# A change to a kernel

A Trainium2 kernel in raw Bass. Each change is traced through the code before it is run; then its result is given, and at the end why.

## The inputs

From the reference program:

~~~python
D_MODEL = 1024
BATCH = 1
SEQ = 1024
DEPTH = 2
CHUNK = 64
N_EVEN = (DEPTH + 1) // 2
N_ODD = DEPTH // 2
RMS_EPS = 1e-6
RWKV_WIDTH = D_MODEL // 2
RWKV_HEAD_DIM = 64
RWKV_HEADS = RWKV_WIDTH // RWKV_HEAD_DIM
RWKV_DECAY_RANK = 64
RWKV_A_RANK = 64
RWKV_GATE_RANK = 128
RWKV_COLS = 3 * RWKV_WIDTH + RWKV_DECAY_RANK + RWKV_A_RANK + RWKV_GATE_RANK
RWKV_GN_EPS = 64e-5
LRU_WIDTH = D_MODEL // 2
LRU_BLOCKS = 8
LRU_BLOCK_DIM = LRU_WIDTH // LRU_BLOCKS
CONV_WIDTH = 4
LRU_C = 8.0
LRU_COLS = 2 * LRU_WIDTH
AB_COLS = RWKV_COLS + LRU_COLS
AB_MIX_WIDTH = RWKV_WIDTH + LRU_WIDTH
HGRN_WIDTH = D_MODEL
HGRN_EXPAND = 128
HGRN_HEADS = HGRN_WIDTH // HGRN_EXPAND
HGRN_COLS = 4 * HGRN_WIDTH
N_GROUPS = 4
EXPERTS_PER_GROUP = 8
N_EXPERTS = N_GROUPS * EXPERTS_PER_GROUP
TOP_K = 2
EXPERT_FF = 512
ROUTE_BLOCK = 128
kernel_name = "hybrid_rwkv7_rglru_hgrn2_hmoe"
~~~

The reference program's inputs, by name, type and shape:

~~~text
x: float32 [1, 1024, 1024]
norm_mix: float32 [2, 1024]
norm_ffn: float32 [2, 1024]
norm_final: float32 [1024]
ab_w_in: float32 [1, 1024, 2816]
rw_mu: float32 [1, 1792]
rw_w0: float32 [1, 512]
rw_w2: float32 [1, 64, 512]
rw_a0: float32 [1, 512]
rw_a2: float32 [1, 64, 512]
rw_g2: float32 [1, 128, 512]
rw_k_k: float32 [1, 512]
rw_k_a: float32 [1, 512]
rw_r_k: float32 [1, 8, 64]
rw_ln_w: float32 [1, 512]
rw_ln_b: float32 [1, 512]
lru_conv_w: float32 [1, 4, 512]
lru_conv_b: float32 [1, 512]
lru_w_a: float32 [1, 8, 64, 64]
lru_b_a: float32 [1, 512]
lru_w_x: float32 [1, 8, 64, 64]
lru_b_x: float32 [1, 512]
lru_lambda: float32 [1, 512]
ab_w_out: float32 [1, 1024, 1024]
c_w_in: float32 [1, 1024, 4096]
c_lower_bound: float32 [2, 1024]
c_norm_w: float32 [1, 1024]
c_w_out: float32 [1, 1024, 1024]
moe_w_group: float32 [2, 1024, 4]
moe_b_group: float32 [2, 4]
moe_w_expert: float32 [2, 1024, 32]
moe_b_expert: float32 [2, 32]
moe_w_gate: float32 [2, 32, 1024, 512]
moe_w_up: float32 [2, 32, 1024, 512]
moe_w_down: float32 [2, 32, 512, 1024]
~~~

## The kernel

This version passes the check below. Parts that the changes do not touch are left out, as marked.

~~~python
from contextlib import ExitStack, contextmanager
import concourse.bass as bass
from concourse import mybir
F32 = mybir.dt.float32
F32R = mybir.dt.float32r
I32 = mybir.dt.int32
U32 = mybir.dt.uint32
ALU = mybir.AluOpType
ACT = mybir.ActivationFunctionType
AX = mybir.AxisListType
P = 128
D = 1024
S = 1024
KT = D // P
TT = S // P
HALF = 512
NH = S // HALF
EPS = 1e-6
W_RW = D // 2
NPAIR = W_RW // P
HD = 64
GN_EPS = 64e-5
AB_COLS = 3 * W_RW + 64 + 64 + 128 + D
AB_TILES = AB_COLS // P
T_R, T_GATE, T_K, T_V, T_WA, T_G, T_XB = 0, 4, 8, 12, 16, 17, 18
RW_TILES = AB_TILES - 8
NCH = S // HD
# ... lines 28 to 34 left out
def take(eng, sem, n=1):
    eng.wait_ge(sem, n)
    eng.sem_inc(sem, -n)
class Chain:
    def __init__(self, eng, sem):
        self.eng, self.sem, self.n = eng, sem, 0
    def __call__(self, ins):
        self.n += 1
        ins.then_inc(self.sem, 1)
        self.eng.wait_ge(self.sem, self.n)
@contextmanager
def phase(nc, c):
    with ExitStack() as ctx:
        sems, tag = [], nc.next_id()
        def sem(name, by_pool_dma=False):
            if by_pool_dma:
                return c.ctx.enter_context(nc.semaphore(f"{name}_{tag}"))
            s = ctx.enter_context(nc.semaphore(name))
            sems.append(s)
            return s
        def sb(name, shape, dt=F32):
            return ctx.enter_context(nc.sbuf_tensor(f"{name}_{tag}", shape, dt))
        yield sem, sb
        with nc.Block() as block:
            @block.gpsimd
            def _(pool):
                for s in sems:
                    pool.sem_clear(s)
def bcast(ap, axis, n):
    ap = ap.unsqueeze(axis)
    shape = list(ap.shape)
    shape[axis] = n
    return ap.to_broadcast(shape)
# ... lines 68 to 70 left out
def mix_in(nc, c, a, proj, h_T, h_low, b):
# ... lines 72 to 74 left out
    ab, bb = b.ab, b.bb
# ... lines 76 to 78 left out
    SLOT = [T_XB, T_XB + 1, T_WA, T_GATE, T_GATE + 1, T_XB + 2, T_XB + 3, T_GATE + 2, T_GATE + 3,
# ... lines 80 to 87 left out
    with phase(nc, c) as (sem, sb):
        x_in = [sem(f"x_in{t}") for t in range(TT)]
        made, gain_in, squared, var_ready, std_ready, hn_ready, turned, h_high_done, h_low_done, order = (
# ... lines 91 to 122 left out
        ps = c.ps
        flat = lambda ap: ap.rearrange("p h n -> p (h n)")
        chunked = lambda ap: ap.rearrange("p (n q) -> p n q", q=HD)
        bank = lambda i: 2 * (i % 2)
        b_za = lambda j: 4
        with nc.Block() as block:
            @block.sync
            def _(sp):
# ... lines 131 to 161 left out
            def _(pool):
# ... lines 163 to 179 left out
                for p in (0, HD):
# ... lines 181 to 183 left out
                    low = c.lower_1[p:p + HD, :].rearrange("p (n h) -> p n h", h=2)
                    keep(low, [[-2, 32], [-1000, 2]], -1, 1)
                    keep(low, [[2, 32], [0, 2]], 1, -1)
                    for i, w in enumerate(LEVELS):
                        up = c.upper[p:p + HD, i, :].rearrange("p (n h q) -> p n h q", h=2, q=w)
# ... lines 189 to 194 left out
            def _(pe):
                def turn(t):
# ... lines 197 to 203 left out
                def project(i, h):
# ... lines 205 to 210 left out
                    tok = slice(h * HALF, (h + 1) * HALF)
# ... lines 212 to 228 left out
                def decay_rate(j):
# ... lines 230 to 235 left out
                    for h in range(NH):
                        tok = slice(h * HALF, (h + 1) * HALF)
# ... lines 238 to 281 left out
            def _(act):
# ... lines 283 to 288 left out
                def high(t):
                    act.wait_ge(turned, t + 1)
                    bk = 4 + 2 * (t % 2)
# ... lines 292 to 297 left out
                def evac(i):
                    act.wait_ge(summed, i + 1)
                    into, src = proj[:, SLOT[i], :], flat(ps[:, bank(i):bank(i) + 2, :])
# ... lines 301 to 342 left out
                def wa_ready():
                    act.wait_ge(mixed, 1)
                    act.activation(proj[0:HD, T_WA, :], proj[0:HD, T_WA, :], ACT.Tanh).then_inc(wa_tanh, 1)
                def decay_rate(j):
                    act.wait_ge(za_summed, j + 1)
                    act.activation(ab[:, j, :], flat(ps[:, 4:6, :]), ACT.Sigmoid, bias=w0[:, j:j + 1]).then_inc(z_done, 1)
                    act.activation(bb[:, j, :], flat(ps[:, 6:8, :]), ACT.Sigmoid, bias=a0[:, j:j + 1]).then_inc(a_done, 1)
# ... lines 350 to 355 left out
                def key_factor(j):
                    act.wait_ge(kk_summed, j + 1)
                    act.wait_ge(a_done, j + 1)
                    act.activation(B4[j], bb[:, j, :], ACT.Identity, scale=k_a[:, j:j + 1], bias=k_a1[:, j:j + 1]).then_inc(mod_done, 1)
# ... lines 360 to 367 left out
                def exps(js):
                    for j in js:
                        act.wait_ge(first_ready, j + 1)
                        act.activation(ab[:, j, :], ab[:, j, :], ACT.Exp, scale=-RATE).then_inc(b3_done, 1)
# ... lines 372 to 388 left out
                for i in range(N):
# ... lines 390 to 424 left out
                    if i == 14:
                        act.wait_ge(mixed, mixed_by[G])
                        act.activation(proj[:, T_G, :], proj[:, T_G, :], ACT.Sigmoid).then_inc(g_done, 1)
# ... lines 428 to 435 left out
            def _(dve):
# ... lines 437 to 440 left out
                def rows(t):
                    dve.wait_ge(std_ready, t + 1)
                    ch(dve.reciprocal(rstd[:, t:t + 1], std[:, t:t + 1]))
                    dve.scalar_tensor_tensor(out=hn[:, t, :], in0=c.res[:, t, :], scalar=rstd[:, t:t + 1], in1=gb,
                                             op0=ALU.mult, op1=ALU.mult).then_inc(hn_ready, 1)
                def low(t):
                    dve.wait_ge(h_high_done, t + 1)
                    bk, tok = 4 + 2 * (t % 2), slice(t * P, (t + 1) * P)
                    dve.tensor_tensor(h_low[:, :, tok], ps[:, bk:bk + 2, :].rearrange("p b (k n) -> p (b k) n", k=4),
                                      h_T[:, :, tok].bitcast(F32), ALU.subtract).then_inc(h_low_done, 1)
# ... lines 451 to 453 left out
                def shift(i):
                    dve.wait_ge(copied, i + 1)
                    into, src = proj[:, SLOT[i], 1:S], flat(ps[:, bank(i):bank(i) + 2, :])[:, 0:S - 1]
# ... lines 457 to 478 left out
                def conv(j):
# ... lines 480 to 483 left out
                    for d in range(1, 4):
                        ins = dve.scalar_tensor_tensor(out=xc[j][:, d:S], in0=xb[:, j, 0:S - d], scalar=cw[:, 3 - d, j:j + 1],
# ... lines 486 to 488 left out
                        else:
                            ins.then_inc(conv_done, 1)
# ... lines 491 to 505 left out
                def decay_sums(js):
# ... lines 507 to 511 left out
                    pair, two = proj[:, T_V + j0:T_V + j0 + 2, :].rearrange("p j (n q) -> p j n q", q=HD), slice(j0, j0 + 2)
                    dve.tensor_copy(mid[:, two], pair[:, :, :, HD // 2 - 1]).then_inc(order, 1)
# ... lines 514 to 517 left out
                    for j in js:
                        ch(dve.tensor_tensor(chunked(B2[j]), chunked(B2[j]), bcast(mid[:, j, :], 2, HD), ALU.subtract))
                        dve.tensor_tensor(ab[:, j, :], B2[j], ab[:, j, :], ALU.subtract).then_inc(first_ready, 1)
                def key_maxima(js):
                    for j in js:
# ... lines 523 to 525 left out
                        bk = 4 + 2 * (j % 2)
                        dve.tensor_scalar(B4[j], flat(ps[:, bk:bk + 2, :]), 1e-24, None, ALU.max).then_inc(kk_max, 1)
                def key_parts(js):
                    for j in js:
                        dve.wait_ge(kk_root, j + 1)
                        ch(dve.tensor_tensor(kk[:, j, :], kk[:, j, :], B4[j], ALU.mult))
                        dve.sem_inc(kk_done_v, 1)
                        ch(dve.tensor_tensor(bb[:, j, :], bb[:, j, :], kk[:, j, :], ALU.mult))
                    for j in js:
                        dve.wait_ge(b3_done, j + 1)
                        dve.scalar_tensor_tensor(out=ab[:, j, :], in0=kk[:, j, :], scalar=-1.0, in1=ab[:, j, :], op0=ALU.mult, op1=ALU.mult)
                        dve.wait_ge(b4_done, j + 1)
                        dve.tensor_tensor(bb[:, j, :], bb[:, j, :], B4[j], ALU.mult)
# ... lines 539 to 544 left out
                for t in range(TT):
                    mean_square(t)
                    if t:
                        low(t - 1)
                    rows(t)
# ... lines 550 to 553 left out
                low(TT - 1)
# ... lines 555 to 571 left out
                    if i == 7:
                        conv(3)
                    if i == 10:
                        power((2, 3))
                    if i == 11:
                        recur((2, 3))
                    if i == 12:
                        decay_sums((0, 1))
                        decay_sums((2, 3))
                    if i == 13:
                        key_maxima((0, 1))
                        key_parts((0, 1))
                    if i == 15:
                        key_maxima((2, 3))
                        key_parts((2, 3))
                    if R0 <= i < V0:
                        queries(i - R0)
def rwkv_chunks(nc, c, proj, b):
    r, k, v = (proj[:, t:t + 4, :] for t in (T_R, T_K, T_V))
    ab, bb = b.ab, b.bb
    y = ab
    NI = 2 * NPAIR
    NTURN = NCH // 2
# ... lines 595 to 858 stand in the diff
    flat = lambda t: t.rearrange("p j s -> p (j s)")
    with phase(nc, c) as (sem, sb):
        names = ("order", "mean_summed", "centred", "squared", "bonus_in", "bonus_summed", "bonus_done", "var_summed",
                 "var_ready", "rstd_done", "ln_done", "g_summed")
        s = {n: sem(n) for n in names}
        bonus, sq, g2 = sb("bonus", [P, NPAIR, S]), sb("squares", [P, NPAIR, S]), sb("g2", [P, W_RW])
        g2_in = sem("g2_in")
        ps = c.ps
        psf = ps[:].rearrange("p b n -> p (b n)")
        with nc.Block() as block:
            @block.sync
            def _(sp):
                sp.dma_start(g2[:], a["rw_g2"][0]).then_inc(g2_in, 16)
            @block.tensor
            def _(pe):
                def head_sums(src, done):
                    for j in range(4):
                        for h in range(NH):
                            last = pe.matmul(ps[:, 2 * j + h, :], c.head_ones[:], src[:, j, h * HALF:(h + 1) * HALF], start=True, stop=True)
                    last.then_inc(s[done], 1)
                head_sums(y, "mean_summed")
                pe.wait_ge(s["bonus_in"], 1)
# ... lines 881 to 887 left out
                for j in range(4):
                    for h in range(NH):
                        last = pe.matmul(ps[:, 2 * j + h, :], g2[:, j * P:(j + 1) * P], proj[:, T_G, h * HALF:(h + 1) * HALF],
                                         start=True, stop=True)
                last.then_inc(s["g_summed"], 1)
            @block.scalar
            def _(act):
                act.wait_ge(s["centred"], 1)
                act.activation(flat(sq[:]), flat(y), ACT.Square).then_inc(s["squared"], 1)
                act.wait_ge(s["var_ready"], 1)
                act.activation(flat(sq[:]), flat(sq[:]), ACT.Ln).then_inc(s["ln_done"], 1)
                act.wait_ge(s["ln_done"], 1)
                act.activation(flat(sq[:]), flat(sq[:]), ACT.Exp, scale=-0.5).then_inc(s["rstd_done"], 1)
            @block.vector
            def _(dve):
                ch = Chain(dve, s["order"])
# ... lines 904 to 906 left out
                dve.sem_inc(s["bonus_in"], 1)
# ... lines 908 to 916 left out
                for j in range(4):
                    dve.tensor_scalar(y[:, j, :], y[:, j, :], b.ln_w[:, j:j + 1], b.ln_b[:, j:j + 1], ALU.mult, ALU.add).then_inc(s["order"], 1)
                ch.n += 4
                dve.wait_ge(s["order"], ch.n)
# ... lines 921 to 923 left out
def moe(nc, c, a, layer, y, w_out, next_gain, fetch=None, h_high=None, h_low=None, out=None):
    gain = a["norm_ffn"][layer]
    last_norm = h_high is None
# ... lines 927 to 932 left out
    with phase(nc, c) as (sem, sb):
# ... lines 934 to 944 left out
        order, summed, group_shift, group_exp, pair_shift, pair_exp, picked, ranked, spread, placed, tables = (
            sem(n) for n in ("order", "summed", "group_shift", "group_exp", "pair_shift", "pair_exp", "picked", "ranked",
# ... lines 947 to 951 left out
        g_done, u_done, silu_ready, hid_ready = sem("g_done"), sem("u_done"), sem("silu_ready"), sem("hid_ready")
        hid_turned, hh_made, hh_ready, hl_ready = sem("hid_turned"), sem("hh_made"), sem("hh_ready"), sem("hl_ready")
        d_done, order_a, order_p, used = sem("d_done"), sem("order_a"), sem("order_p"), sem("used")
        ps = c.ps
# ... lines 956 to 986 left out
        xg = sb("x_rows", [P, D])[:]
# ... lines 988 to 1001 left out
        sel, both, incl, rank, far, rsel = (at[n] for n in ("sel", "sel_both", "counts", "rank", "far", "rank_sel"))
# ... lines 1003 to 1007 left out
        B_P, B_TR, B_L, B_R, B_S, B_T = 0, 5, 4, 5, 6, 7
# ... lines 1009 to 1014 left out
        with nc.Block() as block:
            @block.sync
            def _(sp):
                def expert(b):
                    return sp.value_load(block_expert[0:1, bass.ds(b, 1)], min_val=0, max_val=NE - 1)
                def split_done():
                    take(sp, low_made)
                    sp.sem_inc(w_ready, 1)
                def load(e, pieces, fresh=False):
                    for p in pieces:
# ... lines 1025 to 1027 left out
                        src = w[e if isinstance(e, slice) else bass.ds(e, 1), k0 * P:(k0 + kn) * P].rearrange("e (p k) f -> p (e k) f", k=kn)
                        sp.dma_start(raw[:, p, :].rearrange("p (k f) -> p k f", k=kn), src).then_inc(raw_in[p], 16)
# ... lines 1030 to 1038 left out
                for t in range(TT):
                    sp.wait_ge(hn_ready, t + 1)
                    sp.dma_start(c.rows[t * P:(t + 1) * P, :], hn[:, t % 2, :]).then_inc(rows_in[t % 2], 16)
# ... lines 1042 to 1080 left out
            def _(pool):
# ... lines 1082 to 1104 left out
                def gathered(arrival, landed):
                    pool.wait_ge(arrival, landed)
                    pool.sem_inc(x_ready, 1)
# ... lines 1108 to 1132 left out
            def _(act):
# ... lines 1134 to 1173 left out
                def y_out():
                    take(act, d_done)
                    take(act, y_free)
                    act.copy(yb.rearrange("p (b n) -> p b n", b=2), ps[:, B_Y:B_Y + 2, :]).then_inc(y_ready, 1)
                def step(q, first=False, last=False):
                    if not last:
                        high(range(0, 2))
                        x_high(1 - q)
                        high(range(2, GU))
                    silu()
                    if last:
                        take(act, w_free, 2 * GU)
                    else:
                        high(range(GU, 2 * GU))
                    high(down_p, fresh=first)
                    if not first:
                        y_out()
                    hidden_high()
# ... lines 1192 to 1242 left out
            def _(pe):
                def project(t, h):
# ... lines 1245 to 1249 left out
                    for ys, wp in ((xh, wo_h), (xh, wo_l), (xl, wo_h)):
                        for k in range(KT):
                            ins = pe.matmul(ps[:, B_P + 2 * (t % 2) + h, :], ys[:, t % 2, k, :], wp[:, k, h * HALF:(h + 1) * HALF],
# ... lines 1253 to 1263 left out
                def turn_rows(t):
                    pe.wait_ge(hn_ready, t + 1)
                    if t:
                        pe.wait_ge(copied_a, t)
                        pe.wait_ge(copied_v, t)
                    for h in range(2):
                        for k in range(4):
                            last = pe.transpose(ps[:, B_TR + h, k * P:(k + 1) * P],
                                                hn[:, t % 2, (4 * h + k) * P:(4 * h + k + 1) * P], c.ident[:])
                        last.then_inc(turned, 1)
# ... lines 1274 to 1288 left out
                def triple(bank, high, low, w_h, w_l, first, final, before=None):
                    ins = pe.matmul(ps[:, bank, :], high, w_h, start=first, stop=False)
# ... lines 1291 to 1320 left out
                def step(q, first=False, last=False):
                    take(pe, xh_ready)
                    take(pe, xl_ready)
                    gate_or_up(B_G, 0, q)
                    if not last:
                        turn_x(before=g_done)
                    gate_or_up(B_U, GU, q, before=g_done if last else None)
                    if first:
                        pe.drain().then_inc(u_done, 1)
                    else:
                        down(before=u_done)
                    turn_hidden(before=None if first else d_done)
# ... lines 1333 to 1372 left out
            def _(dve):
# ... lines 1374 to 1388 left out
                def rows(t):
                    dve.wait_ge(std_ready, t + 1)
                    ch(dve.reciprocal(rstd[:, t:t + 1], std[:, t:t + 1]))
                    dve.scalar_tensor_tensor(out=hn[:, t % 2, :], in0=c.res[:, t, :], scalar=rstd[:, t:t + 1], in1=gb,
                                             op0=ALU.mult, op1=ALU.mult).then_inc(hn_ready, 1)
# ... lines 1394 to 1421 left out
                def step(q, last=False):
                    if not last:
                        low(range(0, 2))
                        x_low(1 - q)
                        low(range(2, 2 * GU))
                    hidden()
                    low(down_p)
                    hidden_low()
# ... lines 1430 to 1582 left out
        ps = c.ps
# ... lines 1584 to 1605 left out
            def _(pool):
                assert make_masks(pool) == n_masks
            @block.sync
            def _(sp):
                ORDER = (1, 0, 2, 3)
                sp.dma_start(wt[:], w_t[:, :, ORDER[0] * D:ORDER[0] * D + P]).then_inc(w_in, 16)
                for t, v in ((l0, lower_bound[0]), (l1, lower_bound[1]), (nw, norm_w)):
                    sp.dma_start(t[:], column(v)).then_inc(s["par_in"], 16)
                for m in range(1, 4):
                    take(sp, low_made)
                    sp.sem_inc(w_ready, 1)
                    sp.dma_start(wt[:], w_t[:, :, ORDER[m] * D:ORDER[m] * D + P]).then_inc(w_in, 16)
                with sp.Fori(1, HEADS) as h:
                    for m in range(4):
                        take(sp, low_made)
                        sp.sem_inc(w_ready, 1)
                        c0 = ORDER[m] * D
                        sp.dma_start(wt[:], w_t[:, :, bass.ds(h * P + c0, P)]).then_inc(w_in, 16)
                take(sp, low_made)
                sp.sem_inc(w_ready, 1)
                sp.wait_ge(s["par_in"], 48)
# ... lines 1627 to 1715 left out
                def link(ins):
                    ins.then_inc(s["order_a"], 1)
                    take(act, s["order_a"])
# ... lines 1719 to 1802 left out
                def link(ins):
                    ins.then_inc(s["order"], 1)
                    take(dve, s["order"])
# ... lines 1806 to 1852 left out
                    dve.tensor_tensor(v[:, :, 0:hw], v[:, :, 0:hw], kv[:, :, 0:hw], ALU.mult).then_inc(s["order"], 1)
# ... lines 1854 to 1897 left out
                    dve.sem_inc(s["s_ready"], 1)
# ... lines 1899 to 1932 left out
def trunk(nc, a, out):
    c = Chip()
    with ExitStack() as ctx:
        def sb(name, shape, dt=F32):
            return ctx.enter_context(nc.sbuf_tensor(name, shape, dt))
# ... lines 1938 to 1944 left out
        c.ps = ctx.enter_context(nc.psum_tensor("ps", [P, 8, HALF], F32))
        c.rows = nc.dram_tensor("h_rows", [S, D], F32).ap()
        c.ys = nc.dram_tensor("expert_rows", [2 * S, D], F32).ap()
        with nc.sbuf_tensor("proj", [P, AB_TILES, S], F32) as proj, nc.sbuf_tensor("head_ones", [P, P], F32) as c.head_ones, ExitStack() as mix:
            def mb(name, shape):
                return mix.enter_context(nc.sbuf_tensor(name, shape, F32))
# ... lines 1951 to 1958 left out
            with nc.sbuf_tensor("h_high", [P, KT, S], F32R) as h_T, nc.sbuf_tensor("h_low", [P, KT, S], F32R) as h_low:
# ... lines 1960 to 1966 left out
        with nc.sbuf_tensor("hgrn_y_h", [P, 3 * KT, S], F32):
# ... lines 1968 to 1990 left out
~~~

## The check

Each version is built for the chip and then run in the instruction-level simulator with its race detector on. The run must end, and the outputs must be finite and agree with the reference within bounds. A version can fail by a data race, a semaphore race, a deadlock, NaN or inf, wrong values, a read of memory that it has not written, or a refusal by the build. The simulator fills memory that was never written with NaN and refuses most reads of bytes that still belong to an earlier tile.

## Change 1, to the kernel above

~~~diff
--- before.py
+++ after.py
@@ -595,264 +595,309 @@
     NLV = len(LEVELS) - 1
     W = NPAIR * HD
     with phase(nc, c) as (sem, sb):
-        names = ("staged", "turned_done", "tok_ready", "lt_done", "mt_done", "x_first", "t1_done", "t1_copied",
-                 "dx_done", "x_next", "s_ready", "u_done", "u_copied", "sa_done", "sa_copied", "ds_done", "y_done",
-                 "order", "order_a")
-        s = {n: sem(n) for n in names}
-        AR = sb("stage_ar", [P, 2, 2, NPAIR, 2, HD])
-        tok = sb("row_major", [P, 2, 3, NI, HD])
-        XT = sb("x_inv_t", [P, 2, NI, HD])
-        spare = proj[:, T_XB:T_XB + 4, :].rearrange("p t s -> p (t s)")
-        cut = lambda ap, m: ap.rearrange("p (m i n) -> p m i n", m=m, i=NI)
-        LO = cut(spare[:, 0:NLV * NI * HD], NLV)
-        RB = [sb("masked_rb", [P, NI, HD])[:], cut(spare[:, NLV * NI * HD:6 * NI * HD], 1)[:, 0]]
-        MK = [cut(spare[:, 6 * NI * HD:], 2), cut(sb("masked_k", [P, 2 * NI * HD])[:], 2)]
-        BS, KS, VS = (sb(n, [P, 2, NPAIR, HD]) for n in ("stage_b", "stage_k", "stage_v"))
-        X, T1 = sb("x_inv", [P, NI, HD]), sb("t1", [P, NI, HD])
+        rows_done, tok_ready, lt_done, lt_out, low_out, mt_done, mt_out = (
+            sem(n) for n in ("rows_done", "tok_ready", "lt_done", "lt_out", "low_out", "mt_done", "mt_out"))
+        x_first, lo_done, masks_done, mk_done, order = (sem(n) for n in ("x_first", "lo_done", "masks_done", "mk_done", "order"))
+        t1_done, t1_copied, dx_done, x_next = (sem(n) for n in ("t1_done", "t1_copied", "dx_done", "x_next"))
+        s_ready, u_done, u_copied, sa_done, sa_copied, ds_done, y_done, y_copied = (
+            sem(n) for n in ("s_ready", "u_done", "u_copied", "sa_done", "sa_copied", "ds_done", "y_done", "y_copied"))
+        tok = sb("row_major", [P, 3, 3, NI, HD])
+        XT, X = sb("x_inv_t", [P, 3, NI, HD]), sb("x_inv", [P, 2, NI, HD])
+        LO, T1 = sb("low_levels", [P, NLV, NI, HD]), sb("t1", [P, NI, HD])
+        MK, RB = sb("masked_k", [P, 2, 2, NI, HD]), sb("masked_rb", [P, 2, NI, HD])
+        LT, LW, MT = sb("gram_b", [P, 2, NI, 2, HD]), sb("gram_low", [P, NI, HD]), sb("gram_k", [P, 2, NI, 2, HD])
         U, SA = (sb(n, [P, 2, NPAIR, HD]) for n in ("u_rows", "sa_rows"))
         SS = sb("state", [P, 2, NPAIR, HD])
         sn = sb("state_sum", [P, NPAIR, HD])
         ps = c.ps
         eye = [c.ident[p:p + HD, p:p + HD] for p in (0, HD)]
-        items = [(ci, j) for ci in range(2) for j in range(NPAIR)]
+        halves = ((0, slice(0, HD)), (1, slice(HD, P)))
         rows_of = lambda ap: ap.rearrange("p k (i m n) -> p (k i) m n", m=2, n=HD)
-        mt_rk, lt_rb = rows_of(ps[:, 0:2, :]), rows_of(ps[:, 3:5, :])
-        low = ps[:, 5, :].rearrange("p (i n) -> p i n", n=HD)
-        B_TOK, B_T1, B_DX = (0, 1, 2), (2, 5), (3, 4)
+        gram = rows_of(ps[:, 0:2, :])
+        low = ps[:, 2, :].rearrange("p (i n) -> p i n", n=HD)
+        ROWS = ((k, 2, 2), (v, 0, 0), (bb, 1, 1))
+        t1_at = lambda g: ps[:, 3, g * W:(g + 1) * W]
+        dx_at = lambda g, m: ps[:, 4 + g, m * W:(m + 1) * W]
         o_y, o_sa, o_ds, o_u = ps[:, 6, 0:W], ps[:, 6, W:2 * W], ps[:, 7, 0:W], ps[:, 7, W:2 * W]
-        chunk_items = lambda t, g: t[:, g * NPAIR:(g + 1) * NPAIR, :]
-        def halves():
-            return ((0, slice(0, HD)), (1, slice(HD, P)))
+        of_group = lambda t, g: t[:, g * NPAIR:(g + 1) * NPAIR, :].rearrange("p i n -> p (i n)")
         def js(j):
             return slice(j * HD, (j + 1) * HD)
+        def chunk(f, ci):
+            return slice(f * P + ci * HD, f * P + (ci + 1) * HD)
         with nc.Block() as block:
+            @block.tensor
+            def _(pe):
+                def rows(f, m):
+                    src, bk, _ = ROWS[m]
+                    if f:
+                        pe.wait_ge(low_out if m == 0 else mt_out, f)
+                    for n in range(NI):
+                        ci, j = divmod(n, NPAIR)
+                        for h, q in halves:
+                            last = pe.matmul(ps[q, bk, js(n)], src[q, j, chunk(f, ci)], eye[h], start=True, stop=True)
+                    last.then_inc(rows_done, 1)
+                def gram_b(f, ci):
+                    pe.wait_ge(tok_ready, 3 * f + 2 + ci)
+                    tk = chunk(f, ci)
+                    for j in range(NPAIR):
+                        n = ci * NPAIR + j
+                        for mv, to in ((ab, gram[:, n, 0, :]), (r, gram[:, n, 1, :])):
+                            for h, q in halves:
+                                pe.matmul(to[q], bb[q, j, tk], mv[q, j, tk], start=True, stop=True)
+                        for h, q in halves:
+                            last = pe.matmul(low[q, n], ab[q, j, tk], bb[q, j, tk], start=True, stop=True)
+                    last.then_inc(lt_done, 1)
+                def gram_k(f):
+                    pe.wait_ge(lt_out, 2 * f + 2)
+                    for n in range(NI):
+                        ci, j = divmod(n, NPAIR)
+                        tk = chunk(f, ci)
+                        for m, mv in ((0, ab), (1, r)):
+                            for h, q in halves:
+                                last = pe.matmul(gram[q, n, m, :], k[q, j, tk], mv[q, j, tk], start=True, stop=True)
+                    last.then_inc(mt_done, 1)
+                def t1(f, lv):
+                    pe.wait_ge(lo_done, NLV * f + lv + 1)
+                    if lv == 0:
+                        pe.wait_ge(x_first, f + 1)
+                    for g in range(2):
+                        if lv:
+                            pe.wait_ge(x_next, 2 * (NLV * f + lv) - 1 + g)
+                        for j in range(NPAIR):
+                            for h, q in halves:
+                                n = g * NPAIR + j
+                                last = pe.matmul(t1_at(g)[q, js(j)], LO[q, lv, n, :], X[q, f % 2, n, :], start=True, stop=True)
+                        last.then_inc(t1_done, 1)
+                def dx(f, lv):
+                    for g in range(2):
+                        pe.wait_ge(t1_copied, 2 * (NLV * f + lv) + g + 1)
+                        for j in range(NPAIR):
+                            for h, q in halves:
+                                n = g * NPAIR + j
+                                if lv < NLV - 1:
+                                    pe.matmul(dx_at(g, 0)[q, js(j)], XT[q, f % 3, n, :], T1[q, n, :], start=True, stop=True)
+                                last = pe.matmul(dx_at(g, 1)[q, js(j)], T1[q, n, :], XT[q, f % 3, n, :], start=True, stop=True)
+                        last.then_inc(dx_done, 1)
+                def u(f, ci):
+                    pe.wait_ge(s_ready, 2 * f + ci + 1)
+                    pe.wait_ge(mk_done, f + 1)
+                    for j in range(NPAIR):
+                        n = ci * NPAIR + j
+                        for h, q in halves:
+                            pe.matmul(o_u[q, js(j)], MK[q, f % 2, 0, n, :], tok[q, f % 3, 0, n, :], start=True, stop=False)
+                            last = pe.matmul(o_u[q, js(j)], ab[q, j, chunk(f, ci)], SS[q, ci, j, :], start=False, stop=True)
+                    last.then_inc(u_done, 1)
+                def sa(f, ci):
+                    pe.wait_ge(u_copied, 2 * f + ci + 1)
+                    pe.wait_ge(x_next, 2 * NLV * (f + 1) - 1 + ci)
+                    for j in range(NPAIR):
+                        for h, q in halves:
+                            last = pe.matmul(o_sa[q, js(j)], XT[q, f % 3, ci * NPAIR + j, :], U[q, ci, j, :], start=True, stop=True)
+                    last.then_inc(sa_done, 1)
+                def ds(f, ci):
+                    pe.wait_ge(sa_copied, 2 * f + ci + 1)
+                    for j in range(NPAIR):
+                        n = ci * NPAIR + j
+                        for h, q in halves:
+                            pe.matmul(o_ds[q, js(j)], tok[q, f % 3, 1, n, :], SA[q, ci, j, :], start=True, stop=False)
+                            last = pe.matmul(o_ds[q, js(j)], tok[q, f % 3, 2, n, :], tok[q, f % 3, 0, n, :], start=False, stop=True)
+                    last.then_inc(ds_done, 1)
+                def y_rows(f, ci):
+                    pe.wait_ge(sa_copied, 2 * f + ci + 1)
+                    if f or ci:
+                        pe.wait_ge(y_copied, 2 * f + ci)
+                    for j in range(NPAIR):
+                        n = ci * NPAIR + j
+                        for h, q in halves:
+                            pe.matmul(o_y[q, js(j)], SS[q, ci, j, :], r[q, j, chunk(f, ci)], start=True, stop=False)
+                            pe.matmul(o_y[q, js(j)], SA[q, ci, j, :], RB[q, f % 2, n, :], start=False, stop=False)
+                            last = pe.matmul(o_y[q, js(j)], tok[q, f % 3, 0, n, :], MK[q, f % 2, 1, n, :], start=False, stop=True)
+                    last.then_inc(y_done, 1)
+                for m in range(3):
+                    rows(0, m)
+                gram_b(0, 0)
+                gram_b(0, 1)
+                gram_k(0)
+                for f in range(NTURN):
+                    nxt, seq = f + 1 < NTURN, f > 0
+                    t1(f, 0)
+                    if seq:
+                        u(f - 1, 0)
+                    if nxt:
+                        rows(f + 1, 0)
+                    dx(f, 0)
+                    if nxt:
+                        rows(f + 1, 1)
+                        rows(f + 1, 2)
+                    t1(f, 1)
+                    if seq:
+                        sa(f - 1, 0)
+                    dx(f, 1)
+                    if nxt:
+                        gram_b(f + 1, 0)
+                    t1(f, 2)
+                    if seq:
+                        ds(f - 1, 0)
+                    dx(f, 2)
+                    if nxt:
+                        gram_b(f + 1, 1)
+                    t1(f, 3)
+                    if seq:
+                        u(f - 1, 1)
+                    dx(f, 3)
+                    if seq:
+                        y_rows(f - 1, 0)
+                    t1(f, 4)
+                    if seq:
+                        sa(f - 1, 1)
+                    if nxt:
+                        gram_k(f + 1)
+                    dx(f, 4)
+                    if seq:
+                        ds(f - 1, 1)
+                        y_rows(f - 1, 1)
+                f = NTURN - 1
+                for ci in range(2):
+                    u(f, ci)
+                    sa(f, ci)
+                    if ci == 0:
+                        ds(f, ci)
+                    y_rows(f, ci)
             @block.scalar
             def _(act):
-                def link(ins):
-                    ins.then_inc(s["order_a"], 1)
-                    take(act, s["order_a"])
-                def stage(turn, f, part):
-                    pairs = [(ab, AR[:, f, :, :, 0, :]), (r, AR[:, f, :, :, 1, :]), (bb, BS), (k, KS), (v, VS)]
-                    copies = [(src, dst, ci) for src, dst in pairs for ci in range(2)]
-                    for src, dst, ci in copies[part::3]:
-                        link(act.copy(dst[:, ci], src[:, :, bass.ds(turn * P + ci * HD, HD)]))
-                    if part == 2:
-                        act.sem_inc(s["staged"], 1)
-                def rows_out(f):
-                    take(act, s["turned_done"])
-                    for m in range(3):
-                        link(act.copy(tok[:, f, m].rearrange("p i n -> p (i n)"), ps[:, B_TOK[m], :]))
-                    act.sem_inc(s["tok_ready"], 1)
-                def t1_out():
+                def tok_out(f, m):
+                    act.wait_ge(rows_done, 3 * f + m + 1)
+                    act.copy(tok[:, f % 3, ROWS[m][2]].rearrange("p i n -> p (i n)"), ps[:, ROWS[m][1], :]).then_inc(tok_ready, 1)
+                def gram_out(f, ci):
+                    act.wait_ge(lt_done, 2 * f + ci + 1)
+                    if f >= 2:
+                        act.wait_ge(masks_done, f - 1)
+                    act.copy(LT[:, f % 2, ci * NPAIR:(ci + 1) * NPAIR].rearrange("p i m n -> p (i m n)"), ps[:, ci, :]).then_inc(lt_out, 1)
+                def low_copy(f):
+                    act.wait_ge(lt_done, 2 * f + 2)
+                    if f:
+                        act.wait_ge(x_first, f)
+                    act.copy(LW[:].rearrange("p i n -> p (i n)"), ps[:, 2, :]).then_inc(low_out, 1)
+                def gram_k_out(f):
+                    act.wait_ge(mt_done, f + 1)
+                    if f >= 2:
+                        act.wait_ge(mk_done, f - 1)
+                    act.copy(MT[:, f % 2].rearrange("p i m n -> p (i m n)"), ps[:, 0:2, :].rearrange("p b n -> p (b n)")).then_inc(mt_out, 1)
+                def t1_out(f, lv):
                     for g in range(2):
-                        take(act, s["t1_done"])
-                        act.copy(chunk_items(T1, g).rearrange("p i n -> p (i n)"), ps[:, B_T1[g], 0:W]).then_inc(s["t1_copied"], 1)
-                def u_out(ci):
-                    take(act, s["u_done"])
-                    act.copy(U[:, ci].rearrange("p j n -> p (j n)"), o_u).then_inc(s["u_copied"], 1)
-                def sa_out(ci):
-                    take(act, s["sa_done"])
-                    act.copy(SA[:, ci].rearrange("p j n -> p (j n)"), o_sa).then_inc(s["sa_copied"], 1)
-                def y_out(turn, ci):
-                    take(act, s["y_done"])
-                    link(act.copy(y[:, :, bass.ds(turn * P + ci * HD, HD)], o_y.rearrange("p (j n) -> p j n", j=NPAIR)))
-                def step(f, behind=None, ahead=None, front=True):
-                    seq = behind is not None
-                    if front:
-                        rows_out(f)
+                        act.wait_ge(t1_done, 2 * (NLV * f + lv) + g + 1)
+                        act.copy(of_group(T1, g), t1_at(g)).then_inc(t1_copied, 1)
+                def u_out(f, ci):
+                    act.wait_ge(u_done, 2 * f + ci + 1)
+                    act.copy(U[:, ci].rearrange("p j n -> p (j n)"), o_u).then_inc(u_copied, 1)
+                def sa_out(f, ci):
+                    act.wait_ge(sa_done, 2 * f + ci + 1)
+                    act.copy(SA[:, ci].rearrange("p j n -> p (j n)"), o_sa).then_inc(sa_copied, 1)
+                def y_out(f, ci):
+                    act.wait_ge(y_done, 2 * f + ci + 1)
+                    act.copy(y[:, :, chunk(f, ci)], o_y.rearrange("p (j n) -> p j n", j=NPAIR)).then_inc(y_copied, 1)
+                for m in range(3):
+                    tok_out(0, m)
+                gram_out(0, 0)
+                low_copy(0)
+                gram_out(0, 1)
+                gram_k_out(0)
+                for f in range(NTURN):
+                    nxt, seq = f + 1 < NTURN, f > 0
+                    t1_out(f, 0)
                     if seq:
-                        u_out(0)
-                        sa_out(0)
-                        y_out(behind, 0)
-                    if front:
-                        t1_out()
+                        u_out(f - 1, 0)
+                    if nxt:
+                        tok_out(f + 1, 0)
+                        tok_out(f + 1, 1)
+                    t1_out(f, 1)
+                    if nxt:
+                        tok_out(f + 1, 2)
                     if seq:
-                        u_out(1)
-                        sa_out(1)
-                    if front:
-                        t1_out()
+                        sa_out(f - 1, 0)
+                    t1_out(f, 2)
+                    if nxt:
+                        gram_out(f + 1, 0)
+                    t1_out(f, 3)
+                    if nxt:
+                        low_copy(f + 1)
                     if seq:
-                        y_out(behind, 1)
-                    if front:
-                        for part in range(NLV - 2):
-                            t1_out()
-                            if ahead is not None:
-                                stage(ahead, 1 - f, part)
-                for part in range(3):
-                    stage(0, 0, part)
-                step(0, ahead=1)
-                with act.Fori(0, NTURN // 2 - 1) as i:
-                    step(1, behind=2 * i, ahead=2 * i + 2)
-                    step(0, behind=2 * i + 1, ahead=2 * i + 3)
-                step(1, behind=NTURN - 2)
-                step(0, behind=NTURN - 1, front=False)
-            @block.tensor
-            def _(pe):
-                def turn_rows():
-                    take(pe, s["staged"])
-                    for m, src in enumerate((VS, BS, KS)):
-                        for n, (ci, j) in enumerate(items):
-                            for h, q in halves():
-                                last = pe.matmul(ps[q, B_TOK[m], js(n)], src[q, ci, j, :], eye[h], start=True, stop=True)
-                    last.then_inc(s["turned_done"], 1)
-                def gram_b(f):
-                    for n, (ci, j) in enumerate(items):
-                        for h, q in halves():
-                            pe.matmul(lt_rb[q, n].rearrange("p m n -> p (m n)"), BS[q, ci, j, :],
-                                      AR[q, f, ci, j].rearrange("p m n -> p (m n)"), start=True, stop=True)
-                            last = pe.matmul(low[q, n], AR[q, f, ci, j, 0, :], BS[q, ci, j, :], start=True, stop=True)
-                    last.then_inc(s["lt_done"], 1)
-                def gram_k(f):
-                    take(pe, s["tok_ready"])
-                    for n, (ci, j) in enumerate(items):
-                        for h, q in halves():
-                            last = pe.matmul(mt_rk[q, n].rearrange("p m n -> p (m n)"), KS[q, ci, j, :],
-                                             AR[q, f, ci, j].rearrange("p m n -> p (m n)"), start=True, stop=True)
-                    last.then_inc(s["mt_done"], 1)
-                def t1(lv):
-                    if lv == 0:
-                        take(pe, s["x_first"])
-                    for g in range(2):
-                        if lv:
-                            take(pe, s["x_next"])
-                        for j in range(NPAIR):
-                            for h, q in halves():
-                                n = g * NPAIR + j
-                                last = pe.matmul(ps[q, B_T1[g], js(j)], LO[q, lv, n, :], X[q, n, :], start=True, stop=True)
-                        last.then_inc(s["t1_done"], 1)
-                def dx(lv, f):
-                    for g in range(2):
-                        take(pe, s["t1_copied"])
-                        for j in range(NPAIR):
-                            for h, q in halves():
-                                n = g * NPAIR + j
-                                if lv < NLV - 1:
-                                    pe.matmul(ps[q, B_DX[g], js(j)], XT[q, f, n, :], T1[q, n, :], start=True, stop=True)
-                                last = pe.matmul(ps[q, B_DX[g], js(NPAIR + j)], T1[q, n, :], XT[q, f, n, :], start=True, stop=True)
-                        last.then_inc(s["dx_done"], 1)
-                def u(f, ci):
-                    take(pe, s["s_ready"])
-                    for j in range(NPAIR):
-                        n = ci * NPAIR + j
-                        for h, q in halves():
-                            pe.matmul(o_u[q, js(j)], MK[f][q, 0, n, :], tok[q, f, 0, n, :], start=True, stop=False)
-                            last = pe.matmul(o_u[q, js(j)], AR[q, f, ci, j, 0, :], SS[q, ci, j, :], start=False, stop=True)
-                    last.then_inc(s["u_done"], 1)
-                def sa(f, ci):
-                    take(pe, s["u_copied"])
-                    for j in range(NPAIR):
-                        for h, q in halves():
-                            last = pe.matmul(o_sa[q, js(j)], XT[q, f, ci * NPAIR + j, :], U[q, ci, j, :], start=True, stop=True)
-                    last.then_inc(s["sa_done"], 1)
-                def ds_y(f, ci):
-                    take(pe, s["sa_copied"])
-                    for j in range(NPAIR):
-                        n = ci * NPAIR + j
-                        for h, q in halves():
-                            pe.matmul(o_ds[q, js(j)], tok[q, f, 1, n, :], SA[q, ci, j, :], start=True, stop=False)
-                            last = pe.matmul(o_ds[q, js(j)], tok[q, f, 2, n, :], tok[q, f, 0, n, :], start=False, stop=True)
-                    last.then_inc(s["ds_done"], 1)
-                    for j in range(NPAIR):
-                        n = ci * NPAIR + j
-                        for h, q in halves():
-                            pe.matmul(o_y[q, js(j)], SS[q, ci, j, :], AR[q, f, ci, j, 1, :], start=True, stop=False)
-                            pe.matmul(o_y[q, js(j)], SA[q, ci, j, :], RB[f][q, n, :], start=False, stop=False)
-                            last = pe.matmul(o_y[q, js(j)], tok[q, f, 0, n, :], MK[f][q, 1, n, :], start=False, stop=True)
-                    last.then_inc(s["y_done"], 1)
-                def step(f, seq=True, front=True):
-                    g = 1 - f
-                    if front:
-                        turn_rows()
+                        u_out(f - 1, 1)
+                    if nxt:
+                        gram_out(f + 1, 1)
+                    t1_out(f, 4)
                     if seq:
-                        u(g, 0)
-                        take(pe, s["x_next"], 2)
-                    if front:
-                        gram_b(f)
+                        y_out(f - 1, 0)
+                        sa_out(f - 1, 1)
+                    if nxt:
+                        gram_k_out(f + 1)
                     if seq:
-                        sa(g, 0)
-                    if front:
-                        gram_k(f)
-                    if seq:
-                        ds_y(g, 0)
-                    if front:
-                        t1(0)
-                    if seq:
-                        u(g, 1)
-                    if front:
-                        dx(0, f)
-                    if seq:
-                        sa(g, 1)
-                    if front:
-                        t1(1)
-                    if seq:
-                        ds_y(g, 1)
-                    if front:
-                        dx(1, f)
-                        for lv in range(2, NLV):
-                            t1(lv)
-                            dx(lv, f)
-                step(0, seq=False)
-                with pe.Fori(0, NTURN // 2 - 1):
-                    step(1)
-                    step(0)
-                step(1)
-                step(0, front=False)
+                        y_out(f - 1, 1)
+                f = NTURN - 1
+                for ci in range(2):
+                    u_out(f, ci)
+                    sa_out(f, ci)
+                    y_out(f, ci)
             @block.vector
             def _(dve):
-                def link(ins):
-                    ins.then_inc(s["order"], 1)
-                    take(dve, s["order"])
+                ch = Chain(dve, order)
                 ident64 = b.ident64
-                fl = lambda t: t.rearrange("p i n -> p (i n)")
                 up = lambda lv: bcast(c.upper[:, lv, :], 1, NI)
-                def masks_b(f):
-                    take(dve, s["lt_done"])
-                    link(dve.tensor_tensor(X[:], low, bcast(c.lower_1, 1, NI), ALU.mult))
-                    link(dve.tensor_tensor(X[:], X[:], bcast(ident64, 1, NI), ALU.add))
-                    link(dve.tensor_tensor(XT[:, f], lt_rb[:, :, 0, :], up(0), ALU.mult))
-                    link(dve.tensor_tensor(XT[:, f], XT[:, f], bcast(ident64, 1, NI), ALU.add))
-                    for lv in range(NLV):
-                        dve.tensor_tensor(LO[:, lv], lt_rb[:, :, 0, :], up(lv + 1), ALU.mult)
-                    link(dve.tensor_tensor(RB[f], lt_rb[:, :, 1, :], bcast(c.strict_incl[:, 1, :], 1, NI), ALU.mult))
-                    dve.sem_inc(s["x_first"], 1)
-                def masks_k(f):
-                    take(dve, s["mt_done"])
+                def x_start(f):
+                    dve.wait_ge(low_out, f + 1)
+                    ch(dve.tensor_tensor(X[:, f % 2], LW[:], bcast(c.lower_1, 1, NI), ALU.mult))
+                    dve.tensor_tensor(X[:, f % 2], X[:, f % 2], bcast(ident64, 1, NI), ALU.add).then_inc(x_first, 1)
+                def xt_start(f):
+                    dve.wait_ge(lt_out, 2 * f + 2)
+                    ch(dve.tensor_tensor(XT[:, f % 3], LT[:, f % 2, :, 0, :], up(0), ALU.mult))
+                    dve.tensor_tensor(XT[:, f % 3], XT[:, f % 3], bcast(ident64, 1, NI), ALU.add)
+                def level(f, lv):
+                    dve.tensor_tensor(LO[:, lv], LT[:, f % 2, :, 0, :], up(lv + 1), ALU.mult).then_inc(lo_done, 1)
+                def masks_r(f):
+                    dve.tensor_tensor(RB[:, f % 2], LT[:, f % 2, :, 1, :], bcast(c.strict_incl[:, 1, :], 1, NI), ALU.mult).then_inc(masks_done, 1)
+                    dve.wait_ge(mt_out, f + 1)
                     for m in range(2):
-                        link(dve.tensor_tensor(MK[f][:, m], mt_rk[:, :, m, :], bcast(c.strict_incl[:, m, :], 1, NI), ALU.mult))
-                def x_add(lv, f):
+                        ins = dve.tensor_tensor(MK[:, f % 2, m], MT[:, f % 2, :, m, :], bcast(c.strict_incl[:, m, :], 1, NI), ALU.mult)
+                    ins.then_inc(mk_done, 1)
+                def x_add(f, lv):
                     for g in range(2):
-                        take(dve, s["dx_done"])
+                        dve.wait_ge(dx_done, 2 * (NLV * f + lv) + g + 1)
                         if lv < NLV - 1:
-                            x = fl(chunk_items(X, g))
-                            link(dve.tensor_tensor(x, x, ps[:, B_DX[g], 0:W], ALU.add))
-                        xt = fl(chunk_items(XT[:, f], g))
-                        dve.tensor_tensor(xt, xt, ps[:, B_DX[g], W:2 * W], ALU.add).then_inc(s["x_next"], 1)
-                def state(turn, ci):
-                    take(dve, s["ds_done"])
-                    link(dve.tensor_tensor(sn[:], SS[:, ci], o_ds.rearrange("p (j n) -> p j n", j=NPAIR), ALU.add))
-                    stepc = b.step[:, :, bass.ds(2 * turn + ci, 1)].to_broadcast([P, NPAIR, HD])
-                    dve.tensor_tensor(SS[:, 1 - ci], sn[:], stepc, ALU.mult).then_inc(s["s_ready"], 1)
-                def step(f, behind=None, front=True):
-                    if front:
-                        masks_b(f)
-                    if behind is not None:
-                        state(behind, 0)
-                    if front:
-                        masks_k(f)
-                        x_add(0, f)
-                    if behind is not None:
-                        state(behind, 1)
-                    if front:
-                        for lv in range(1, NLV):
-                            x_add(lv, f)
-                link(dve.memset(SS[:, 0], 0.0))
-                dve.sem_inc(s["s_ready"], 1)
-                step(0)
-                with dve.Fori(0, NTURN // 2 - 1) as i:
-                    step(1, behind=2 * i)
-                    step(0, behind=2 * i + 1)
-                step(1, behind=NTURN - 2)
-                step(0, behind=NTURN - 1, front=False)
+                            xg = of_group(X[:, f % 2], g)
+                            dve.tensor_tensor(xg, xg, dx_at(g, 0), ALU.add)
+                        xt = of_group(XT[:, f % 3], g)
+                        dve.tensor_tensor(xt, xt, dx_at(g, 1), ALU.add).then_inc(x_next, 1)
+                def state(f, ci):
+                    dve.wait_ge(ds_done, 2 * f + ci + 1)
+                    ch(dve.tensor_tensor(sn[:], SS[:, ci], o_ds.rearrange("p (j n) -> p j n", j=NPAIR), ALU.add))
+                    stepc = b.step[:, :, 2 * f + ci:2 * f + ci + 1].to_broadcast([P, NPAIR, HD])
+                    dve.tensor_tensor(SS[:, 1 - ci], sn[:], stepc, ALU.mult).then_inc(s_ready, 1)
+                dve.memset(SS[:, 0], 0.0).then_inc(s_ready, 1)
+                x_start(0)
+                xt_start(0)
+                level(0, 0)
+                for f in range(NTURN):
+                    nxt, seq = f + 1 < NTURN, f > 0
+                    level(f, 1)
+                    x_add(f, 0)
+                    level(f, 2)
+                    level(f, 3)
+                    x_add(f, 1)
+                    level(f, 4)
+                    if seq:
+                        state(f - 1, 0)
+                    x_add(f, 2)
+                    masks_r(f)
+                    x_add(f, 3)
+                    if nxt:
+                        x_start(f + 1)
+                    x_add(f, 4)
+                    if nxt:
+                        xt_start(f + 1)
+                        level(f + 1, 0)
+                    if seq:
+                        state(f - 1, 1)
+                state(NTURN - 1, 0)
 def rwkv_finish(nc, c, a, proj, b):
     r, k, v = (proj[:, t:t + 4, :] for t in (T_R, T_K, T_V))
     y = b.ab
~~~

### Trace

1. The diff, hunk by hunk.
- Semaphores: the `s` dict with `take` becomes 25 named semaphores waited on cumulatively: 7, then 5, 4 and 8, so 24 plus the three-part grouping below.
- Buffers: the staging tiles AR, BS, KS, VS go. `tok` and `XT` get 3 slots (f % 3). `X`, `MK`, `RB`, `LT`, `MT` get 2. `LO`, `T1`, `LW` have one. The spare part of `proj` is no longer used.
- Banks: 0-1 gram (and rows v, bb), 2 low (and rows k), 3 t1 for both groups, 4-5 dx, 6 y/sa, 7 ds/u.
- PE, Activation and Vector streams are unrolled over NTURN = 8 turns.

2. Semaphore count: 7 + 5 + 4 + 8 = 24 against 19 before. Other phases open more names, and the total is far from 256 where printed. No fault there.

3. Space. Per partition, NI·HD·4 = 2048 B. Old: AR 2·2·4·2·64·4 = 8192, tok 12288, XT 4096, RB 2048, MK 4096, BS/KS/VS 6144, X and T1 4096, total 40960 plus U/SA/SS/sn. New: tok 3·3·2048 = 18432, XT 6144, X 4096, LO 5·2048 = 10240 (NLV = 5, since t1 runs lv 0..4), T1 2048, MK 8192, RB 4096, LT 8192, LW 2048, MT 8192, total 71680. U/SA/SS/sn: 2048·3+1024 = 7168 in both. Growth is 30720 B, so the total matters. Live in this phase: `proj` of AB_TILES = 2816/128 = 22 tiles (3·512+256+1024 = 2816), 22·4096 = 90112 B; `c.res` presumably 32768; ab and bb 16384 each = 32768. That is 155648, plus 71680+7168 = 234496, beyond 208 KiB or so.

4. Does that sum hold? The declaration of `c.res` is in an omitted part. It is read as `c.res[:, t, :]`, t over 8, in both `mix_in` and `moe`, with D columns, in an instruction that takes SBUF: 32768 B. Could ab, bb lie elsewhere? `ab[:, j, :]` is [P, 4, 1024] and bb likewise; each is 16384 B. `mb` exists for mix-lifetime tiles, and T_XB slots are used for other things, so they could be views into `proj`. `b.ab` could not be a view of T_R, T_K, T_V, live here; T_GATE (4 tiles) is a possible home for one of them, as is T_XB (4 tiles). The old code used T_XB as spare, so neither sits there. T_GATE is the LRU gate or its output, needed later for mixing.

5. Compare with other phases to bound the base. In `mix_in`, proj, h_T and h_low coexist: h_T and h_low are KT·S·4 = 32768 each, 65536 in all, opened inside the mix scope. Base + 65536 + mix_in's own tiles fits in about 208 KiB in the passing code. That phase has `hn` [P, TT, D] 32768 unless it aliases, plus weights. With proj 90112 + res 32768 + ab/bb 32768 + 65536 = 221184, which already exceeds about 208 KiB, in a passing kernel. So one of the assumed items aliases. Line `ab, bb = b.ab, b.bb` in `mix_in` uses both while decay_rate runs with h_T still open.

6. A correction to step 3 follows: ab and bb cannot both be separate allocations beside proj, res, h_T and h_low at fp32, unless the usable space is larger. `hgrn_y_h` [P, 24, S] = 98304 later sits beside res. In the mixer, `ab` may view part of `h_low`, or proj slots. Without those lines the base is between 90112+32768 = 122880 and 155648, plus constants such as ident and head_ones. If nothing else is live, 122880 + 78848 = 201728, leaving about 11,100 B for constants and `b.step`. The constants include ident 512 and head_ones 512. The total cannot be formed, and the space question stays open.

7. If ab and bb were inside h_T/h_low, those are closed by the `with` before `rwkv_chunks` unless it runs inside; the omitted lines decide. In the passing code `y = ab` is read by rwkv_finish, where bonus and sq 32768 + g2 2048 = 34816 are allocated. That is smaller than the new 78848, so it gives no bound.

8. Bank 0-1 reuse. `rows(f,0)` writes bank 2 after `low_out >= f`; `low_copy(f-1)` increments it, closed. `rows(f,1)` (v, bank 0) waits `mt_out >= f`, given by gram_k_out(f-1). rows(f,2) writes bank 1 under the same wait. `gram_b(f,0)` waits tok_ready 3f+2: tok_out 0 and 1, bank 2 and 0 emptied; it writes bank 0 and low items 0-3 of bank 2. gram_b(f,1) waits 3f+3: bank 1. Bank by bank this is right, as an item takes 128 columns and 4 items a bank.

9. Bank collision at low: gram_b(f,1) writes bank 2 while low_copy waits lt_done 2f+2, after both. gram_out(f,0) reads bank 0 while gram_b(f,1) writes bank 1 and 2. Clean. gram_k waits lt_out 2f+2; Activation's later accesses to banks 0-1 have finished. rows(f+1,0) waits low_out f+1.

10. Bank 3 holds both t1 groups: PE writes group 1 at columns 256-511 while Activation reads group 0 at 0-255. The sequence: `t1(f,lv)` for g=0 increments t1_done; `t1_out` g=0 waits that and copies `ps[:, 3, 0:256]`. Meanwhile PE proceeds to g=1; for lv ≥ 1 it waits only `x_next >= 2(NLV f+lv)-1+g`, for lv = 0 nothing at all. The PE write and the Activation read share bank 3 and all quadrants, unordered. The Trainium skill's PSUM page says any two engines on one bank × quadrant at once collide, disjoint columns included. The old code used `B_T1 = (2, 5)` and `W` columns of each bank.

11. Do old shapes show the check tolerates same-bank sharing? Old o_y and o_sa share bank 6, but: ds_y writes o_y after sa_copied; o_sa written by sa(g,1) after u_copied(1), while Activation's y_out(0) comes before u_out(1) on its in-order queue; so that bank was ordered. Old B_DX: banks 3 and 4 separate. Old bank 7: u(g,1) waits s_ready, after state read o_ds. So the old code keeps engines apart per bank strictly; no tolerance is shown.

12. New bank 6: y_rows(f-1,0) writes o_y; sa(f-1,1) writes o_sa in the same bank while y_out(f-1,0) reads o_y; sa waits u_copied, whose u_out(f-1,1) precedes y_out in Activation order. Nothing makes sa wait for y_copied, so PE writes bank 6 while Activation reads it. A second conflict. Also dx(g): dve reads bank 4+g, both m in one bank, after dx_done; the next write follows t1_copied, behind x_next. That one is ordered.

13. Timing of step 10 at f=0, lv=0: group 0 finishes, Activation starts its copy as PE issues group 1's 8 small matmuls. The overlap is near certain, for group 1's matmuls follow back to back.

14. Remaining places. T1 rewrite: t1_out(f,lv+1,g) waits t1_done, behind x_next of dx(lv), so dx's read of T1 is over. LO level 0 of f+1 is written after x_add(f,4), well past t1(f,0). X RAW without `ch`, `ch` absent between X multiply and its PE reader: x_first increments on the last add. `xt_start`'s final add carries no increment, yet later dve ops in order cover x_add; x_add's wait on dx_done, which follows lo_done of level 0, issued after it. `masks_r` reads LT in time. Deadlock: lo_done(f,lv) needs earlier work only; x_start(f+1) waits low_out, issued by Activation after t1_out(f,3), before t1_out(f,4), which PE reaches; no cycle seen.

15. Weighing. Space cannot be totalled and would come first if exceeded; its growth is 30 KiB. The printed lines certainly leave the bank 3 pair unordered on every turn, and bank 6 too. The forecast is a data race through a PSUM bank conflict, with a build refusal for space as the rival.

Verdict before the run: it fails with a data race (chance of passing: 22 in 100).

### Result

The version failed with a data race.

~~~text
PsumBankConflict: PSUM bank conflict (core 0): Activation READ(ps) and the earlier PE WRITE(ps) both use PSUM bank 3, partitions 0-31, and nothing orders them: the earlier instruction is PE instruction #1319 and engine Activation is only synchronized with PE instructions through #1312.
Prior Instruction I-2447 :  PE Matmult out=[dt.float32@ps_set+1984:[[4096, 64], [1, 64]]] in=[dt.float32@x_inv_2296_set+448:[[1024, 64], [1, 64]], dt.float32@low_levels_2296_set+448:[[2560, 64], [1, 64]]] start_tensor_calc=True stop_tensor_calc=True tile_size=(64, 64) tile_position=(0, 0) 
Current Instruction I-6488 : ACT TensorCopy wait:S[t1_done]>=1 out=[dt.float32@t1_2296_set:[[512, 128], [1, 256]]] in=[dt.float32@ps_set+1536:[[4096, 128], [1, 256]]]  update:S[t1_copied]++1
~~~

## Trying a fix

Step 10 found this: PE #1319 writes offset 1984 in bank 3, group 1, while Activation's `t1_done>=1` copy reads 256 columns from 1536, synchronized only through #1312. Group 1 must await group 0's `t1_copied`. Step 12's bank 6 pair needs `sa` to await `y_copied`.

~~~diff
--- before.py
+++ after.py
@@ -664,4 +664,6 @@
                         if lv:
                             pe.wait_ge(x_next, 2 * (NLV * f + lv) - 1 + g)
+                        if g:
+                            pe.wait_ge(t1_copied, 2 * (NLV * f + lv) + 1)
                         for j in range(NPAIR):
                             for h, q in halves:
@@ -691,4 +693,6 @@
                     pe.wait_ge(u_copied, 2 * f + ci + 1)
                     pe.wait_ge(x_next, 2 * NLV * (f + 1) - 1 + ci)
+                    if ci:
+                        pe.wait_ge(y_copied, 2 * f + 1)
                     for j in range(NPAIR):
                         for h, q in halves:
~~~

The first wait orders group 0's read before group 1's write; `dx` already waits for both copies before bank 3 is reused. The second orders `y_out(f, 0)` before `sa(f, 1)`. Activation reaches both copies using only PE work issued earlier, so no cycle appears. No buffer grows, and the run got past the build. Left-out lines and a hidden later fault are the remaining risk, but the other banks and slots recount as ordered, so passing is likely. Chance of passing: 85 in 100.

The patched version passed the check.

The passing run, which was not on a chip, confirms that the patch clears the bank 3 fault. It cures it by real order, giving up the overlap of group 1's `t1` matmuls with group 0's copy, while the per-group signals stay. The bank 6 wait in `sa` was not tested alone and gives up `sa(f, 1)` running beside `y_out(f, 0)`. With it, the `y_copied` wait in `y_rows(f, 1)` is redundant.

## Why change 1 failed

The deciding rule is on the Trainium skill's PSUM page: two engines on one bank and quadrant must be ordered, even at disjoint columns. Before the change, `B_T1 = (2, 5)` gave the two groups separate banks, so a completion signal per group was safe. That page measured `PSUM_COLLISION`, status 1004 and wrong data in colliding reads, so a chip would likely be harmed too (not run).

The trace in hindsight. The forecast was right. Step 10 decided it, from the shared bank and the missing wait. Step 1's "25 named semaphores" is false: there are 24, as step 2 counts. Step 3's "beyond 208 KiB" is false: the patched version has the same tiles and builds; 234496 rested on a guessed base. Step 14's "`ch` absent between X multiply and its PE reader" is false: `x_start` wraps the multiply in `ch`. Steps 4 to 7 rested on left-out declarations; the result settles that space suffices.

Step 12's second conflict, `sa` writing bank 6 during `y_out`, holds by the code, though no run reported it. The patched version does not have it: `sa(f, 1)` waits for the `y_copied` increment of `y_out(f, 0)`. Step 15's claim that bank 6 is unordered on every turn is false for the last one: there Activation runs `y_out(f, 0)` before `u_out(f, 1)`, whose `u_copied` increment `sa(f, 1)` awaits.

To carry over. When a change packs outputs that had separate PSUM banks into one bank, check that each read of the bank by another engine is ordered against every PE write to the same bank and quadrant: it must wait for the writes before it, and each later write must wait for the read.
